# A change to a kernel

A Trainium2 kernel in raw Bass. Each change is traced through the code before it is run; then its result is given, and at the end why.

## The inputs

From the reference program:

~~~python
D_MODEL = 2048
BATCH = 1
SEQ = 256
DEPTH = 1
PLE_DIM = 256
EPS = 1e-6
N_HEADS_MLA = 16
Q_LORA = 512
KV_LORA = 512
QK_NOPE = 128
QK_ROPE = 64
V_DIM = 128
QK_DIM = QK_NOPE + QK_ROPE
ROPE_THETA = 10000.0
Q_BLOCK = 128
SSM_EXPAND = 2
D_INNER = SSM_EXPAND * D_MODEL
SSM_HEADDIM = 64
N_HEADS_SSM = D_INNER // SSM_HEADDIM
SSM_GROUPS = 8
HEADS_PER_GROUP = N_HEADS_SSM // SSM_GROUPS
D_STATE = 128
CONV_WIDTH = 4
CHUNK = 256
CONV_DIM = D_INNER + 2 * SSM_GROUPS * D_STATE
D_FF = ((8 * D_MODEL // 3 + 255) // 256) * 256
IN_SPLITS = (Q_LORA, KV_LORA, QK_ROPE, D_INNER, CONV_DIM, N_HEADS_SSM, D_MODEL, D_MODEL)
D_IN_PROJ = Q_LORA + KV_LORA + QK_ROPE + D_INNER + CONV_DIM + N_HEADS_SSM + 2 * D_MODEL
kernel_name = "hybrid_mla_ssd_gated_block"
~~~

The reference program's inputs, by name, type and shape:

~~~text
x: float32 [1, 256, 2048]
p: float32 [1, 1, 256, 256]
positions: int32 [1, 256]
mix_norm_pre: float32 [1, 2048]
mix_norm_post: float32 [1, 2048]
w_in: float32 [1, 2048, 15488]
q_norm: float32 [1, 512]
w_uq: float32 [1, 512, 3072]
kv_norm: float32 [1, 512]
w_ukv: float32 [1, 512, 4096]
conv_w: float32 [1, 4, 6144]
conv_b: float32 [1, 6144]
dt_bias: float32 [1, 64]
a_log: float32 [1, 64]
d_skip: float32 [1, 64]
ssm_norm: float32 [1, 4096]
w_attn_o: float32 [1, 2048, 2048]
w_ssm_o: float32 [1, 4096, 2048]
w_out: float32 [1, 2048, 2048]
ffn_norm_pre: float32 [1, 2048]
ffn_norm_post: float32 [1, 2048]
w_gate: float32 [1, 2048, 5632]
w_up: float32 [1, 2048, 5632]
w_down: float32 [1, 5632, 2048]
ple_norm_pre: float32 [1, 2048]
ple_norm_post: float32 [1, 2048]
w_ple_gate: float32 [1, 2048, 2048]
w_ple: float32 [1, 256, 2048]
~~~

## The kernel

This version passes the check below. Parts that the changes do not touch are left out, as marked.

~~~python
from contextlib import ExitStack
import numpy as np
import concourse.bass as bass
from concourse import mybir
F32 = mybir.dt.float32
F32R = mybir.dt.float32r
I32 = mybir.dt.int32
ALU = mybir.AluOpType
ACT = mybir.ActivationFunctionType
D_MODEL, SEQ, PLE_DIM, EPS = 2048, 256, 256, 1e-6
HEADS, Q_LORA, KV_LORA, NOPE, ROPE, VDIM = 16, 512, 512, 128, 64, 128
QK = NOPE + ROPE
SCALE = float(QK) ** -0.5
THETA = 10000.0
D_INNER, GROUPS, STATE, PDIM = 4096, 8, 128, 64
HEADS_SSM = D_INNER // PDIM
# ... lines 17 to 23 left out
C_X = C_Z + D_INNER
C_B = C_X + D_INNER
C_DT = C_X + CONV_DIM
C_GA = C_DT + HEADS_SSM
C_GS = C_GA + D_MODEL
P = 128
KT = D_MODEL // P
NEG = -1.0e30
# ... lines 32 to 38 stand in the diff
    "at": (4, 8),
    "ao": (8, 8),
    "wo": (8, 4),
# ... lines 42 to 60 left out
def build(nc, x, p_in, positions, mix_norm_pre, mix_norm_post, w_in, q_norm, w_uq, kv_norm, w_ukv,
# ... lines 62 to 64 left out
    V, S, T = nc.vector, nc.scalar, nc.tensor
# ... lines 66 to 74 left out
    END = H0 + 16384
# ... lines 76 to 86 left out
    cst = const("cst", [P, 384])
    ident, tri, ones, tri_ones = cst[:, 0:128], cst[:, 128:256], cst[:, 256:384], cst[:, 128:384]
# ... lines 89 to 97 left out
    kr, r_q, r_kv = keep[:, 0, :], keep[:, 1, :], keep[:, 2, :]
# ... lines 99 to 103 left out
    raw = at("raw", [P, RING, CHUNK], RAW0)
    whi = at("whi", [P, RING, CHUNK], HI0, F32R)
    wlo = at("wlo", [P, RING, CHUNK], LO0, F32R)
    u = at("u", [P, KT, 2, SEQ], U0, F32R)
    g = at("g", [P, 44, 2, SEQ], G0, F32R)
    m = at("m", [P, KT, SEQ], T0)
# ... lines 110 to 120 stand in the diff
    dsk = prep("dsk", [P, HEADS_SSM])
    d_xb, d_e, d_r, d_s, d_s2, d_q, da = (prep(n, [P, 2, HEADS_SSM])
                                          for n in ("d_xb", "d_e", "d_r", "d_s", "d_s2", "d_q", "da"))
    cumt = prep("cumt", [HEADS_SSM, SEQ])
    ssm = region(T0, END)
    acc_q = ssm("acc_q", [P, 2, SEQ])
    rs = ssm("rs", [P, 3, SEQ])
# ... lines 128 to 172 left out
    psum = nc.alloc_psum_tensor("acc", [P, 8, 512], F32)
    def bank(b):
        return psum[:, b, :]
# ... lines 176 to 180 left out
    def sem(name):
        if name not in names:
            names[name] = nc.alloc_semaphore(name)
        return names[name]
    raw_in = [sem(f"raw_in{i}") for i in range(RING)]
    w_in4 = w_in.rearrange("(q t p) n -> q p t n", t=4, p=P)
# ... lines 187 to 193 left out
    w_dn = w_down.rearrange("(t p) n -> p t n", p=P)
    w_pg4 = w_ple_gate.rearrange("(q t p) n -> q p t n", t=4, p=P)
# ... lines 196 to 206 stand in the diff
            if q == 0:
                return [w_in4[k][:, :, ds(it * STATE + first, STATE)] for first in (C_B, C_B + GROUPS * STATE)]
            first_col = {1: C_X, 2: C_X + 256, 3: C_Z, 4: C_Z + 256}[q]
            return [w_in4[k][:, :, ds(it * 512 + first_col, 256)]]
        if phase == "cq":
            q, k = divmod(c, 4)
            return [w_in4[k][:, :, 256 * q:256 * q + 256]]
        if phase == "so":
            if c < 4:
                return [w_in4[c][:, :, ds(it * 256 + C_GS, 256)]]
            return [w_so4[c - 4][:, :, ds(it * 256, 256)]]
        if phase == "at":
            if c < 2:
                return [w_uq2[c][:, :, ds(it * (2 * QK) + first, n)]
                        for first, n in ((0, NOPE), (QK, NOPE), (NOPE, ROPE), (QK + NOPE, ROPE))]
            return [w_ukv4[:, :, ds(it * 512 + 256 * hd + NOPE * (c - 2), NOPE)] for hd in range(2)]
        if phase == "ao":
            if c < 4:
                return [w_in4[c][:, :, ds(it * 256 + C_GA, 256)]]
            return [w_ao4[c - 4][:, :, ds(it * 256, 256)]]
        if phase == "wo":
            q, k = divmod(c, 4)
            return [w_wo4[k][:, :, ds(it * 512 + 256 * q, 256)]]
        if phase == "ff":
            return [(w_g4 if c < 4 else w_u4)[c % 4][:, :, ds(it * 256, 256)]]
        if phase == "dn":
            q, k = divmod(c, 12)
            return [w_dn[:, DN_AT[k]:DN_AT[k] + DN_KT[k], ds(it * 512 + 256 * q, 256)]]
        if phase == "pl":
            return [w_pl2[:, :, 512 * c:512 * c + 512]]
# ... lines 237 to 244 stand in the diff
        if phase == "dn":
            return DN_KT[c % 12] * 256
# ... lines 247 to 253 stand in the diff
        n = n + GROUPS
        if phase == "cq" or phase == "so":
            return n
        more = 3 if c % RING < 2 else 1
        return n + more * (it + 1) if phase == "at" else n + more * PHASES["at"][1]
    ctx = ExitStack()
    block = ctx.enter_context(nc.Block())
    @block.sync
# ... lines 262 to 271 stand in the diff
        sp.dma_start(rows[0:48, 1, :], conv_b.rearrange("(t p) -> t p", p=P)).then_inc(sem("rows_in"), 16)
        sp.dma_start(rows[48:80, 1, :], ssm_norm.rearrange("(t p) -> t p", p=P)).then_inc(sem("rows_in"), 16)
        for i in range(2):
            sp.dma_start(rows[0:96, 2 + i, :],
                         conv_w[2 * i:2 * i + 2, :].rearrange("a (t p) -> (a t) p", p=P)) \
                .then_inc(sem("rows_in"), 16)
# ... lines 278 to 287 stand in the diff
                o = 0
                for src in parts:
# ... lines 290 to 297 stand in the diff
                with sp.Fori(first, its) as it:
                    for c_ in range(per):
                        load(it, c_)
        out_view = out.rearrange("(b p) d -> p b d", p=P)
        for q in range(4):
            sp.wait_ge(sem("ot_ready"), 2 * q + 2)
            sp.dma_start(out_view[:, :, 512 * q:512 * q + 512],
                         ot[:, :, 512 * q:512 * q + 512]).then_inc(sem("out_done"), 16)
        sp.wait_ge(sem("out_done"), 64)
    @block.gpsimd
    def _(pool):
# ... lines 309 to 321 left out
        pool.wait_ge(sem("ssm_lo"), GROUPS + CREDIT["ssm_lo"])
# ... lines 323 to 331 left out
    def _(pe):
        for name, n in CREDIT.items():
            pe.sem_inc(sem(name), n)
        def mm3(o, wh, wl, xh, xl, start, stop):
            T.matmul(o, wh, xh, start=start, stop=False, skip_group_check=True)
            T.matmul(o, wh, xl, start=False, stop=False, skip_group_check=True)
            return T.matmul(o, wl, xh, start=False, stop=stop, skip_group_check=True)
        def begin(phase, it, c):
            pe.wait_ge(sem("lo_ready"), num(phase, it, c) + 1)
        def ring(c, n):
            slot = c % RING
            return (whi[:, slot, :].rearrange("p (t n) -> p t n", n=n),
                    wlo[:, slot, :].rearrange("p (t n) -> p t n", n=n))
        def chunk(phase, it, c, banks, src, kts, start, stop, cols=256):
            begin(phase, it, c)
            wh, wl = ring(c, cols)
            for i, b in enumerate(banks):
                for j, kt in enumerate(kts):
                    if phase in ("ff", "dn"):
                        T.matmul(bank(b), wh[:, j, i * P:i * P + P], src[:, kt, :, :].rearrange("p a s -> p (a s)"),
                                 start=start and j == 0, stop=False, skip_group_check=True)
                        last = T.matmul(bank(b)[:, 0:SEQ], wl[:, j, i * P:i * P + P], src[:, kt, 0, :],
                                        start=False, stop=stop and j == len(kts) - 1, skip_group_check=True)
                        continue
                    last = mm3(bank(b)[:, 0:SEQ], wh[:, j, i * P:i * P + P], wl[:, j, i * P:i * P + P],
                               src[:, kt, 0, :], src[:, kt, 1, :],
                               start and j == 0, stop and j == len(kts) - 1)
            last.then_inc(sem("chunk_done"), 1)
        def group(phase, it, c0, banks, src, k0=0, n=4, after=None):
            for i in range(n):
# ... lines 362 to 367 stand in the diff
        for i, n in enumerate((V_KEEP, 80, 96, 96)):
# ... lines 369 to 398 stand in the diff
            T.matmul(bank(6)[:, 0:64], tri, da[:, 0, :], start=True, stop=True)
            T.matmul(bank(6)[:, 64:128], ones, da[:, 0, :], start=True, stop=False)
            T.matmul(bank(6)[:, 64:128], tri, da[:, 1, :], start=False, stop=True).then_inc(sem("cum_mm"), 1)
            T.matmul(bank(7)[0:64, 0:SEQ], da[:, 0, :], tri_ones, start=True, stop=False)
            T.matmul(bank(7)[0:64, P:SEQ], da[:, 1, :], tri, start=False, stop=True).then_inc(sem("cum_mm"), 1)
        def ssd_step(it, c_):
# ... lines 405 to 409 left out
            if c_ in (0, 3):
                blk = c_ // 3
                if blk:
                    pe.wait_ge(sem("cbm_ev"), it)
                for t in range(4):
                    last = T.transpose(bank(7 - blk)[:, t * P:t * P + P], xs[:, t, blk * P:blk * P + P], ident)
                last.then_inc(sem("xtr_mm"), 1)
            if c_ in (5, 7, 9, 11):
# ... lines 418 to 425 left out
                T.matmul(bank(b)[:, 0:256], xdt[:, 0, p, 0:128], ea[:, 0:256], start=True, stop=False,
                         skip_group_check=True)
                T.matmul(bank(b)[:, 128:256], xdt[:, 1, p, 0:128], ea[:, 256:384], start=False, stop=False,
                         skip_group_check=True)
                T.matmul(bank(b)[:, 128:256], xdt[:, 1, p, 64:192], eb[:, 256:384], start=False, stop=False,
                         skip_group_check=True)
                T.matmul(bank(b)[:, 0:256], xdt[:, 0, p, 64:192], eb[:, 0:256], start=False, stop=True,
                             skip_group_check=True).then_inc(sem("y_mm"), 1)
            if c_ == 14:
                pe.wait_ge(sem("sq_ready"), it)
# ... lines 436 to 462 stand in the diff
        ssm_group(0)
        with pe.Fori(1, GROUPS) as it:
            ssm_group(it)
        for c_ in range(16):
            q, k = divmod(c_, 4)
            banks = ((4, 5), (0, 1), (2, 3), (4, 5))[q]
            if k == 0 and q == 0:
                pe.wait_ge(sem("conv_done"), GROUPS * 6 - 4)
            if k == 0 and q in (1, 2):
                pe.wait_ge(sem("z_act"), GROUPS)
# ... lines 473 to 476 left out
        def so_iter(it, after=None):
# ... lines 478 to 480 left out
            if isinstance(it, int):
                pe.wait_ge(sem("ssm_lo"), GROUPS + CREDIT["ssm_lo"])
            group("so", it, 4, (2, 3), g, n=8)
        def norms_qkv(i):
            if i == 3:
                pe.wait_ge(sem("accq"), ACCQ[4])
                for k in range(2):
                    pe.wait_ge(sem("ms"), GROUPS)
# ... lines 489 to 495 left out
        T.matmul(bank(4)[:, SEQ:2 * SEQ], dupk, kr[0:64, :], start=True, stop=True).then_inc(sem("krot_mm"), 1)
        pe.wait_ge(sem("rkv_ready"), 1)
        for blk in range(2):
            last = T.transpose(bank(5)[:, blk * P:blk * P + P], r_kv[:, blk * P:blk * P + P], ident)
        last.then_inc(sem("rkvt_mm"), 1)
        with pe.Fori(1, 8) as it:
            so_iter(it)
        def attn_rot(it):
# ... lines 504 to 508 left out
            T.matmul(bank(6)[:, 0:SEQ], rotm, qp[:, :], start=True, stop=True).then_inc(sem("rot_mm"), 1)
        def attn_scores(it):
# ... lines 511 to 516 left out
            for hd in range(2):
                for q, o, n in ((0, 0, 128), (1, 128, 256)):
                    t = slice(q * P, q * P + P)
                    T.matmul(bank(4 + hd)[:, o:o + n], qn[:, hd, t], kn[:, hd, 0:n], start=True, stop=False)
                    last = T.matmul(bank(4 + hd)[:, o:o + n], qr[:, hd, t], kpe[:, 0:n], start=False, stop=True)
                last.then_inc(sem("scores_mm"), 1)
        def attn_turn(it):
            for hd in range(2):
# ... lines 525 to 530 left out
                for j in range(3):
                    last = T.transpose(bank(6 + hd)[:, j * P:j * P + P], sc[:, hd, j * P:j * P + P], ident)
                last.then_inc(sem("pt_mm"), 1)
        def attn_values(it):
# ... lines 535 to 541 left out
            last.then_inc(sem("av_mm"), 1)
# ... lines 543 to 594 left out
        for c_ in range(4):
# ... lines 596 to 599 left out
        def ao_iter(it, after=None):
# ... lines 601 to 624 left out
        def two_groups(phase, it, src, k0, free, after=None, gate=None):
# ... lines 626 to 634 left out
        def in_turns(phase, step):
            for c_ in range(8):
                k, q = divmod(c_, 2)
                if q == 0:
                    for j in (2 * k, 2 * k + 1):
# ... lines 640 to 644 left out
                        last.then_inc(sem("hss_mm"), 1)
                    pe.wait_ge(sem("u_lo"), KT * (step + 1) + 4 * k + 4)
# ... lines 647 to 649 left out
        def x_again(c_):
            if c_ in (0, 1, 4, 5):
# ... lines 652 to 655 left out
                for b in (4 + 2 * (i % 2), 5 + 2 * (i % 2)):
# ... lines 657 to 659 left out
                    for k in range(2):
                        for blk in range(2):
                            last = T.transpose(bank(b)[:, k * SEQ + blk * P:k * SEQ + blk * P + P],
                                               x_tok2[:, blk, (kt + k) * P:(kt + k) * P + P], ident)
                    last.then_inc(sem("ht_mm"), 1)
# ... lines 665 to 667 left out
        def ss_total(phase, acc, sq_t, b):
# ... lines 669 to 672 left out
            for k in range(2):
                last = T.matmul(bank(b)[:, 0:SEQ], ones, sq_t[:, k, :], start=False, stop=k == 1,
                                skip_group_check=True)
            last.then_inc(sem("tot_mm"), 1)
# ... lines 677 to 689 left out
        def dn_iter(it):
            for c_ in range(24):
# ... lines 692 to 696 left out
                if isinstance(it, int) and c_ == 12:
                    pe.wait_ge(sem("p_in"), 16)
                    for i in range(2):
                        for blk in range(2):
                            last = T.transpose(bank(4)[:, i * SEQ + blk * P:i * SEQ + blk * P + P],
                                               p_tok[:, blk, i * P:i * P + P], ident)
                    last.then_inc(sem("pt8_mm"), 1)
# ... lines 704 to 712 left out
        for c_ in range(4):
# ... lines 714 to 727 left out
        for j in range(8):
# ... lines 729 to 731 left out
            for blk in range(2):
                for k in range(2):
                    last = T.transpose(bank(j)[:, blk * SEQ + k * P:blk * SEQ + k * P + P],
                                       h[:, 2 * j + k, blk * P:blk * P + P], ident)
# ... lines 736 to 745 stand in the diff
            act.wait_ge(sem("chunk_done"), num(phase, it, c_last) + 1)
        def rstd(src, tmp, name, n):
            act.wait_ge(sem(name + "_ms"), n)
# ... lines 749 to 761 stand in the diff
            for k in range(2):
# ... lines 763 to 772 stand in the diff
                                 scale=gp_main[:, 18 + t:19 + t], bias=gp_main[:, 24 + t:25 + t]) \
                                     .then_inc(sem("conv_acc"), 1)
# ... lines 775 to 791 stand in the diff
        def ssm_side(it, c_):
            if c_ == 2:
                group_end("ssm", it - 1, 19)
                act.wait_ge(sem("ssm_lo"), it - 1 + CREDIT["ssm_lo"])
                S.activation(z[:, :, :], psum[:, 0:4, 0:SEQ], ACT.Silu).then_inc(sem("z_act"), 1)
            if c_ in (5, 6, 9, 11):
                p = (5, 6, 9, 11).index(c_)
# ... lines 799 to 801 left out
            if c_ == 14:
                act.wait_ge(sem("yz"), it * 4)
                S.activation(sq[:, :, :], z[:, :, :], ACT.Square).then_inc(sem("sq_ready"), 1)
            if c_ == 18:
# ... lines 806 to 808 left out
                S.activation(rs[:, 1, :], rs[:, 1, :], ACT.Exp, scale=-0.5).then_inc(sem("r0"), 1)
                act.wait_ge(sem("yn"), it * 4)
# ... lines 811 to 824 stand in the diff
        with act.Fori(1, GROUPS) as it:
            for c_ in range(20):
                split("ssm", it, c_)
                ssm_side(it, c_)
                ssm_main(it, c_)
        def split_c(q):
# ... lines 831 to 839 left out
            S.activation(sqc, psum[:, b:b + 2, 0:SEQ], ACT.Square).then_inc(sem("c_sq"), 1)
        for c_ in range(20):
# ... lines 842 to 849 left out
        for c_ in range(4, 12):
            split("so", 0, c_)
            if c_ == 5:
# ... lines 853 to 855 left out
                for k, r in ((0, r_q), (1, r_kv)):
                    act.wait_ge(sem("qkv_ln"), k + 1)
                    S.activation(r, r, ACT.Exp, scale=-0.5).then_inc(sem("qkv_r0"), 1)
            if c_ == 6:
                act.wait_ge(sem("ssm_lo"), GROUPS + CREDIT["ssm_lo"])
# ... lines 861 to 870 left out
        def attn_side(it, c_):
            later = not (isinstance(it, int) and it == 1)
            if c_ == 0 and later:
                for hd in range(2):
# ... lines 875 to 877 left out
                    S.activation(pt[:, hd, :], bank(6 + hd)[:, 0:384], ACT.Copy).then_inc(sem("pt_ev"), 1)
            if c_ == 1 and later:
                act.wait_ge(sem("av_mm"), it - 1)
                S.activation(g[:, bass.ds(it * 2 - 4, 2), 0, :], bank(7).rearrange("p (a s) -> p a s", a=2),
                             ACT.Copy).then_inc(sem("o_hi"), 1)
            if c_ == 3 and not (isinstance(it, int) and it > 8):
                for hd in range(2):
                    for q, o, n in ((0, 0, 128), (1, 128, 256)):
                        act.wait_ge(sem("smax"), it * 2 - 1 + hd)
                        S.activation(sc[:, hd, o:o + n], sc[:, hd, o:o + n], ACT.Exp,
                                     bias=nm[:, hd, q:q + 1], scale=SCALE,
                                     accum_out=ls[:, hd, q:q + 1]).then_inc(sem("pexp"), 1)
        for c_ in range(4):
            split("at", 0, c_)
        for c_ in range(4):
# ... lines 893 to 902 left out
        def ao_hi(it):
            act.wait_ge(sem("mixed"), it)
            S.activation(g[:, bass.ds(it * 2 + 14, 2), 0, :], prod[:, :, :], ACT.Copy).then_inc(sem("ao_hi"), 1)
        for c_ in range(8):
# ... lines 907 to 934 left out
        def h_copy(n):
            act.wait_ge(sem("ht_mm"), n + 1)
            b = (4, 5, 6, 7)[n % 4]
            S.activation(h[:, 2 * n:2 * n + 2, :], bank(b)[:, :], ACT.Copy).then_inc(sem("h_ev"), 1)
        for c_ in range(8):
# ... lines 940 to 947 left out
        for c_ in range(4):
# ... lines 949 to 973 left out
        def gate_half(it, c_last, b):
            group_end("ff", it, c_last)
            S.activation(gx[:, :, :], psum[:, b:b + 2, SEQ:2 * SEQ], ACT.Copy).then_inc(sem("gx_cp"), 1)
# ... lines 977 to 979 left out
        def ff_side(it, c_):
            if c_ == 2:
                group_end("ff", it - 1, 7)
                S.activation(ux[:, :, :], psum[:, 2:4, SEQ:2 * SEQ], ACT.Copy).then_inc(sem("ux_cp"), 1)
            if c_ == 3:
                act.wait_ge(sem("ff_prod"), it)
                S.activation(g[:, bass.ds(it * 2 - 2, 2), 0, :], fu[:, :, :], ACT.Copy).then_inc(sem("ff_hi"), 1)
# ... lines 987 to 990 left out
        for c_ in range(8):
# ... lines 992 to 1002 left out
        def dn_half(k, last_chunk, b):
            group_end("dn", *last_chunk)
            S.activation(dx[:, :, :], psum[:, b:b + 2, SEQ:2 * SEQ], ACT.Copy).then_inc(sem("dx_cp"), 1)
        def dn_square(k, tile):
            act.wait_ge(sem("dn_acc"), k + CREDIT["dn_acc"])
            act.wait_ge(sem("dn_cp"), k + 1 + CREDIT["dn_cp"])
            S.activation(sq_d[:, :, :], m[:, bass.ds(tile, 2), :], ACT.Square).then_inc(sem("dn_sq"), 1)
# ... lines 1010 to 1019 left out
        for c_ in range(24):
# ... lines 1021 to 1032 left out
        for c_ in range(4):
# ... lines 1034 to 1037 left out
        def ee_out(n):
            act.wait_ge(sem("chunk_done"), BASE["pl"] + n + 1)
            S.activation(ee[:, 4 * n:4 * n + 4, :], psum[:, 4:8, 0:SEQ], ACT.Copy).then_inc(sem("ee_ev"), 1)
# ... lines 1041 to 1050 left out
        def pg_side(k, last_chunk, b, c_, tile):
# ... lines 1052 to 1054 left out
            else:
                act.wait_ge(sem("pg_e"), k + 1)
                act.wait_ge(sem("pg_acc"), k + CREDIT["pg_acc"])
                S.activation(sq_n[:, 0, :, :], ee[:, bass.ds(tile, 2), :], ACT.Square).then_inc(sem("pg_sq"), 1)
# ... lines 1059 to 1063 left out
        for c_ in range(8):
# ... lines 1065 to 1076 left out
        rstd(keep[:, 0, :], keep[:, 1, :], "tot", 3)
        for j in range(8):
            act.wait_ge(sem("ot_mm"), j + 1)
            S.activation(ot[:, :, 2 * j * P:2 * j * P + 2 * P],
                             bank(j)[:, :].rearrange("p (b n) -> p b n", b=2), ACT.Copy) \
                                 .then_inc(sem("ot_ready"), 1)
# ... lines 1083 to 1089 stand in the diff
        def group_end(phase, it, c_last):
            dve.wait_ge(sem("chunk_done"), num(phase, it, c_last) + 1)
        def both(r):
            return r.unsqueeze(1).to_broadcast([P, 2, SEQ])
        steps = [0]
        def link(ins):
            steps[0] += 1
            ins.then_inc(sem("dve_step"), 1)
            dve.wait_ge(sem("dve_step"), steps[0])
        def newton(ms, r0, tmp, final, dst=None):
            link(V.tensor_tensor(tmp, r0, r0, ALU.mult))
            link(V.scalar_tensor_tensor(tmp, tmp, -0.5, ms, ALU.mult, ALU.mult))
            ins = V.scalar_tensor_tensor(tmp if dst is None else dst, tmp, 1.5, r0, ALU.add, ALU.mult)
            if final:
# ... lines 1104 to 1116 stand in the diff
        V.tensor_copy(pv[:, :], pv_all[:, 0:V_KEEP]).then_inc(sem("pv_kept"), 1)
        for b in range(8):
            dve.wait_ge(sem("u_hi"), 2 * b + 2)
            for k in range(2):
                kt = 2 * b + k
                V.scalar_tensor_tensor(u[:, kt, 1, :], bank(b)[:, k * SEQ:k * SEQ + SEQ],
# ... lines 1123 to 1130 stand in the diff
        V.tensor_copy(gp_taps[:, :, :, 0:4], taps[:, :, 0:32].rearrange("p a (g t) -> p a g t", t=4))
        for i in range(2):
            V.tensor_copy(gp_taps[:, :, :, 4 + i], taps[:, :, 32 + 8 * i:40 + 8 * i])
# ... lines 1134 to 1138 left out
        for i in range(2):
            half = slice(64 * i, 64 * i + 64)
            last = V.tensor_copy(gp_all[half, :, 34:38],
                                 dsk[half, :].rearrange("p (g t i) -> p g t i", t=4, i=2)[:, :, :, i])
            if i == 0:
                link(last)
        last.then_inc(sem("gp_all"), 1)
        dve.wait_ge(sem("gp_all"), 1)
# ... lines 1147 to 1153 stand in the diff
            link(V.tensor_scalar(d_r[:, :, :], d_e[:, :, :], 2.0, None, ALU.add))
            link(V.reciprocal(d_r[:, :, :], d_r[:, :, :]))
            link(V.tensor_tensor(d_s[:, :, :], d_e[:, :, :], d_r[:, :, :], ALU.mult))
            link(V.tensor_tensor(d_s2[:, :, :], d_s[:, :, :], d_s[:, :, :], ALU.mult))
            link(V.tensor_scalar(d_q[:, :, :], d_s2[:, :, :], 2.0 / 15, None, ALU.mult))
# ... lines 1159 to 1166 left out
        def conv_rest(it, pair, tiles, banks):
            for k, a in enumerate((2, 1, 0)):
                for i, (t, b) in enumerate(zip(tiles, banks)):
                    if k == 0:
                        dve.wait_ge(sem("conv_acc"), it * 6 + (2 * pair + i + 1))
                    else:
                        dve.wait_ge(sem("conv_tap"), it * 12 + (4 * pair + 2 * (k - 1) + i + 1))
                    sh = 3 - a
                    ins = V.scalar_tensor_tensor(xs[:, t, sh:SEQ], bank(b)[:, 0:SEQ - sh],
                                                 gp_main[:, 6 * a + t:6 * a + t + 1], xs[:, t, sh:SEQ],
# ... lines 1177 to 1192 stand in the diff
            for hd in (2 * p, 2 * p + 1):
                if hd >= 4:
                    dve.wait_ge(sem("y_mm"), it * 4 - 4 + (hd - 4) // 2 + 1)
                for blk, o, n in ((0, 0, 256), (1, 256, 128)):
                    V.tensor_scalar(e[:, hd % 4, o:o + n], cumb[:, hd, SEQ - n:SEQ], cum_g[:, blk, hd:hd + 1],
# ... lines 1198 to 1202 left out
        def x_dt(it, blk):
            dve.wait_ge(sem("xtr_mm"), it * 2 - 1 + blk)
# ... lines 1205 to 1208 left out
        def y_gate(it, p):
# ... lines 1210 to 1212 left out
            V.scalar_tensor_tensor(yb[:, p % 2, :], xs[:, p, :], gp_side[:, 4 + p:5 + p],
                                       bank(7 - p % 2)[:, 0:SEQ], ALU.mult, ALU.add).then_inc(sem("y_skip"), 1)
            dve.wait_ge(sem("y_skip"), it * 4 - 3 + p)
            V.tensor_tensor(z[:, p, :], z[:, p, :], yb[:, p % 2, :], ALU.mult).then_inc(sem("yz"), 1)
        def ssm_side(it, c_):
# ... lines 1218 to 1272 left out
            if c_ == 19:
                dve.wait_ge(sem("ssm_hi"), it)
                tiles = bass.ds(it * 4 - 4, 4)
                V.tensor_tensor(g[:, tiles, 1, :], z[:, :, :], g[:, tiles, 0, :].bitcast(F32), ALU.subtract) \
# ... lines 1277 to 1288 stand in the diff
                dve.wait_ge(sem("cumt_ev"), 1)
        with dve.Fori(1, GROUPS) as it:
            for c_ in range(20):
                split("ssm", it, c_)
                ssm_side(it, c_)
                ssm_main(it, c_)
        def split_c(q):
# ... lines 1296 to 1304 left out
            if q % 2 == 0:
                V.tensor_tensor(acc, sqc[:, 0, :], sqc[:, 1, :], ALU.add).then_inc(sem("accq"), 1)
            else:
                V.tensor_tensor(acc, acc, sqc[:, 0, :], ALU.add).then_inc(sem("accq"), 1)
                dve.wait_ge(sem("accq"), ACCQ[q] + 1)
                V.tensor_tensor(acc, acc, sqc[:, 1, :], ALU.add).then_inc(sem("accq"), 1)
        for c_ in range(20):
# ... lines 1312 to 1334 left out
        for c_ in range(4, 12):
# ... lines 1336 to 1431 left out
        for c_ in range(4):
# ... lines 1433 to 1446 left out
        for c_ in range(4):
# ... lines 1448 to 1469 left out
        for c_ in range(8):
# ... lines 1471 to 1490 left out
        for c_ in range(8):
# ... lines 1492 to 1504 left out
        for c_ in range(4):
# ... lines 1506 to 1512 left out
        def residual(step, src, w_post, w_next, extra=None):
# ... lines 1514 to 1530 left out
                        .then_inc(sem("u_lo"), 1)
# ... lines 1532 to 1572 left out
        for c_ in range(8):
# ... lines 1574 to 1596 left out
        for c_ in range(24):
# ... lines 1598 to 1611 left out
        for c_ in range(4):
# ... lines 1613 to 1641 left out
        for c_ in range(8):
# ... lines 1643 to 1657 left out
        for c_ in (0, 2, 3):
# ... lines 1659 to 1697 left out
~~~

## The check

Each version is built for the chip and then run in the instruction-level simulator with its race detector on. The run must end, and the outputs must be finite and agree with the reference within bounds. A version can fail by a data race, a semaphore race, a deadlock, NaN or inf, wrong values, a read of memory that it has not written, or a refusal by the build. The simulator fills memory that was never written with NaN and refuses most reads of bytes that still belong to an earlier tile.

## Change 1, to the kernel above

~~~diff
--- before.py
+++ after.py
@@ -32,7 +32,7 @@
 RING = 4
 CHUNK = 1024
 PHASES = {
-    "kr": (4, 1),
+    "bc": (4, 1),
     "ssm": (20, 8),
     "cq": (16, 1),
     "so": (12, 8),
@@ -110,11 +110,11 @@
     h = at("h", [P, KT, SEQ], H0)
     first = region(G0, G0 + 32 * 2048)
     x_tok = first("x_tok", [P, 2, D_MODEL])
-    xn_tok = first("xn_tok", [P, 2, D_MODEL])
     sq_tok = first("sq_tok", [P, D_MODEL])
+    dg = first("dg", [P, 2, P])
     rows = first("rows", [P, 4, P])
     pv_all = first("pv_all", [P, V_ALL])
-    st0 = first("st0", [P, 8])
+    st0 = first("st0", [P, 2, 8])
     prep = region(G0 + 32 * 2048, G0 + 36 * 2048)
     dtb = prep("dtb", [P, HEADS_SSM])
     alog = prep("alog", [P, HEADS_SSM])
@@ -196,11 +196,15 @@
     w_pl2 = w_ple.rearrange("(t p) n -> p t n", p=P)
     D_IN = w_in.shape[1]
     TURNS = ("ff", "pg")
+    def rope_dt(phase, it, c):
+        return phase == "ssm" and isinstance(it, int) and it == 0 and c < 4
     def source(phase, it, c):
         ds = bass.ds
         if phase in TURNS and isinstance(it, int):
             c = c % 2 * 4 + c // 2
-        if phase == "kr":
+        if phase == "bc":
+            return [w_in4[c][:, :, first:first + STATE] for first in (C_B, C_B + GROUPS * STATE)]
+        if rope_dt(phase, it, c):
             return [w_in4[c][:, :, first:first + 64] for first in (C_KR, C_DT)]
         if phase == "ssm":
             q, k = divmod(c, 4)
@@ -237,8 +241,8 @@
         q, k = divmod(c, 4)
         return [w_pg4[k][:, :, ds(it * 512 + 256 * q, 256)]]
     FIRST_COLUMN = {"so": (4,), "at": (0, 2), "ao": (4,), "wo": (0,), "ff": (0, 4), "dn": (0,), "pg": (0,)}
-    def width(phase, c):
-        if phase == "kr":
+    def width(phase, it, c):
+        if rope_dt(phase, it, c):
             return 4 * P
         if phase == "at" and c < 2:
             return 2 * 2 * QK
@@ -247,7 +251,7 @@
         return CHUNK
     def loads(phase, it, c):
         n = it * (PHASES[phase][0] // RING) + (BASE[phase] // RING + c // RING + 2)
-        if phase == "kr":
+        if phase == "bc":
             return n
         if phase == "ssm":
             return n + (it + 1)
@@ -262,10 +266,13 @@
     def _(sp):
         x_view = x.rearrange("(b p) d -> b p d", p=P)
         for b in range(2):
-            sp.dma_start(x_tok[:, b, :], x_view[b]).then_inc(sem(f"x_in{b}"), 16)
-        sp.dma_start(cst[:, :], cst_in).then_inc(sem("cst_in"), 16)
-        vec = [(mix_norm_pre, 16, 0), (mix_norm_post, 16, 16), (ffn_norm_pre, 16, 32), (ffn_norm_post, 16, 48),
-               (ple_norm_pre, 16, 64), (ple_norm_post, 16, 80), (q_norm, 4, 96), (kv_norm, 4, 100)]
+            for i in range(2):
+                cols = slice(1024 * i, 1024 * i + 1024)
+                sp.dma_start(x_tok[:, b, cols], x_view[b][:, cols]).then_inc(sem(f"x_in{b}{i}"), 16)
+        for src, o in zip(source("bc", 0, 0), (0, STATE)):
+            sp.dma_start(raw[:, 0, :].rearrange("p (t n) -> p t n", t=4)[:, :, o:o + STATE], src) \
+                .then_inc(raw_in[0], 16)
+        vec = [(ffn_norm_pre, 16, 32), (ffn_norm_post, 16, 48), (ple_norm_pre, 16, 64), (ple_norm_post, 16, 80)]
         for v, n, at_row in vec:
             sp.dma_start(rows[at_row:at_row + n, 0, :], v.rearrange("(t p) -> t p", p=P)) \
                 .then_inc(sem("rows_in"), 16)
@@ -278,10 +285,10 @@
         for phase, (per, its) in PHASES.items():
             def load(it, c):
                 slot = c % RING
-                w = width(phase, c)
+                w = width(phase, it, c)
                 parts = source(phase, it, c)
                 dst = raw[:, slot, 0:w].rearrange("p (t n) -> p t n", t=parts[0].shape[1])
-                if phase != "kr":
+                if phase != "bc":
                     sp.wait_ge(sem("lo_ready"), num(phase, it, c) - RING + 1)
                     if c in FIRST_COLUMN.get(phase, ()):
                         sp.sem_inc(sem("slot_free"), 1)
@@ -290,8 +297,8 @@
                     sp.dma_start(dst[:, :, o:o + src.shape[2]], src).then_inc(raw_in[slot], 16)
                     o += src.shape[2]
             first = 0
-            if its == 1 or phase in TURNS:
-                for c_ in range(per):
+            if its == 1 or phase in TURNS or phase == "ssm":
+                for c_ in range(1 if phase == "bc" else 0, per):
                     load(0, c_)
                 first = 1
             if its > 1:
@@ -362,6 +369,17 @@
                 chunk(phase, it, c0 + i, banks, src, range(k0 + 4 * i, k0 + 4 * i + 4), i == 0, i == n - 1)
                 if after:
                     after(i)
+        def x_transposed(b, blk):
+            for k in range(2):
+                kt = 2 * b + k
+                last = T.matmul(bank(b)[:, k * SEQ + blk * P:k * SEQ + blk * P + P],
+                                x_tok[:, blk, kt * P:kt * P + P], dg[:, blk, :], start=True, stop=True,
+                                skip_group_check=True)
+            if blk:
+                last.then_inc(sem("xt_mm"), 1)
+        pe.wait_ge(sem("dg_ready"), 1)
+        for b in range(7):
+            x_transposed(b, 0)
         pe.wait_ge(sem("cst_in"), 16)
         pe.wait_ge(sem("rows_in"), 12 * 16)
         at_col = 0
@@ -369,30 +387,27 @@
             last = T.transpose(bank(7)[:, at_col:at_col + n], rows[0:n, i, :], cst[0:n, 0:n])
             at_col += n
         last.then_inc(sem("pv_mm"), 1)
-        for b in range(8):
-            if b == 0:
-                pe.wait_ge(sem("xn_ready"), 2)
-            if b == 7:
-                pe.wait_ge(sem("pv_ev"), 1)
-            for k in range(2):
-                for blk in range(2):
-                    kt = 2 * b + k
-                    last = T.transpose(bank(b)[:, k * SEQ + blk * P:k * SEQ + blk * P + P],
-                                       xn_tok[:, blk, kt * P:kt * P + P], ident)
-            last.then_inc(sem("xt_mm"), 1)
+        pe.wait_ge(sem("dg_ready"), 2)
+        for b in range(7):
+            x_transposed(b, 1)
+        pe.wait_ge(sem("pv_ev"), 1)
+        x_transposed(7, 0)
+        x_transposed(7, 1)
         for c_ in range(4):
-            begin("kr", 0, c_)
-            pe.wait_ge(sem("u_lo"), max(6, 4 * c_ + 4))
+            pe.wait_ge(sem("u_lo"), 4 * c_ + 4)
+            chunk("bc", 0, c_, (0, 1), u, range(4 * c_, 4 * c_ + 4), c_ == 0, c_ == 3)
+        def rope_dt_chunk(c_):
+            begin("ssm", 0, c_)
             wh, wl = ring(c_, 128)
             for j in range(4):
                 kt = 4 * c_ + j
-                last = mm3(bank(0)[:, 0:SEQ], wh[:, j, :], wl[:, j, :], u[:, kt, 0, :], u[:, kt, 1, :],
+                last = mm3(bank(6)[:, 0:SEQ], wh[:, j, :], wl[:, j, :], u[:, kt, 0, :], u[:, kt, 1, :],
                            kt == 0, kt == KT - 1)
             last.then_inc(sem("chunk_done"), 1)
         def dt_by_tokens():
             pe.wait_ge(sem("kr_ev"), 1)
             for blk in range(2):
-                last = T.transpose(bank(1 + blk)[:, 0:64], kr[64:P, blk * P:blk * P + P], cst[64:P, 64:P])
+                last = T.transpose(bank(7)[:, 64 * blk:64 * blk + 64], kr[64:P, blk * P:blk * P + P], cst[64:P, 64:P])
             last.then_inc(sem("dt_mm"), 1)
         def cum_sums():
             pe.wait_ge(sem("da_ready"), 1)
@@ -436,27 +451,28 @@
                 for t in range(4):
                     last = T.matmul(bank(7)[:, 0:256], ones, sq[:, t, :], start=t == 0, stop=t == 3)
                 last.then_inc(sem("ss_mm"), 1)
+        head_banks = ((6, 6), (4, 5), (2, 3), (0, 1), (2, 3))
         def ssm_group(it):
             head = isinstance(it, int)
             for c_ in range(20):
                 q, k = divmod(c_, 4)
-                banks = ((4, 5), (0, 1), (2, 3), (0, 1), (2, 3))[q]
+                banks = (head_banks if head else ((4, 5), (0, 1), (2, 3), (0, 1), (2, 3)))[q]
                 if k == 0:
                     if q == 0 and not head:
                         pe.wait_ge(sem("conv_done"), it * 6 - 4)
-                    if q == 1 and head:
-                        pe.wait_ge(sem("kr_ev"), 1)
-                        pe.wait_ge(sem("dt_xb"), 2)
                     if q in (1, 2) and not head:
                         pe.wait_ge(sem("z_act"), it)
                     if q == 3:
                         pe.wait_ge(sem("conv_done"), it * 6 + 4)
                     if q == 4:
                         pe.wait_ge(sem("conv_done"), it * 6 + 6)
+                if head and q == 0:
+                    rope_dt_chunk(c_)
+                    continue
                 chunk("ssm", it, c_, banks, u, range(4 * k, 4 * k + 4), k == 0, k == 3)
-                if head and c_ == 0:
+                if head and c_ == 5:
                     dt_by_tokens()
-                if head and c_ == 11:
+                if head and c_ == 13:
                     cum_sums()
                 if not head:
                     ssd_step(it, c_)
@@ -736,10 +752,15 @@
             last.then_inc(sem("ot_mm"), 1)
     @block.scalar
     def _(act):
+        S.preload_act_table_set("natural_log_exp_and_others")
+        act.dma_start(cst[:, :], cst_in).then_inc(sem("cst_in"), 16)
+        for v, n, at_row in ((mix_norm_pre, 16, 0), (mix_norm_post, 16, 16), (q_norm, 4, 96), (kv_norm, 4, 100)):
+            act.dma_start(rows[at_row:at_row + n, 0, :], v.rearrange("(t p) -> t p", p=P)) \
+                .then_inc(sem("rows_in"), 16)
         def split(phase, it, c):
-            slot, w = c % RING, width(phase, c)
+            slot, w = c % RING, width(phase, it, c)
             act.wait_ge(raw_in[slot], loads(phase, it, c) * 16)
-            if phase != "kr":
+            if phase != "bc":
                 act.wait_ge(sem("chunk_done"), num(phase, it, c) - RING + 1)
             S.activation(whi[:, slot, 0:w], raw[:, slot, 0:w], ACT.Copy).then_inc(sem("hi_ready"), 1)
         def group_end(phase, it, c_last):
@@ -749,13 +770,16 @@
             S.activation(tmp, src, ACT.Ln).then_inc(sem(name + "_ln"), 1)
             act.wait_ge(sem(name + "_ln"), n)
             S.activation(tmp, tmp, ACT.Exp, scale=-0.5).then_inc(sem(name + "_r0"), 1)
-        for b in range(2):
-            act.wait_ge(sem(f"x_in{b}"), 16)
-            S.activation(sq_tok[:, :], x_tok[:, b, :], ACT.Square, accum_out=st0[:, b:b + 1]) \
+        def x_square(b):
+            act.wait_ge(sem(f"x_in{b}0"), 16)
+            if b:
+                act.wait_ge(sem("x_ssq"), 1)
+            S.activation(sq_tok[:, 0:1024], x_tok[:, b, 0:1024], ACT.Square, accum_out=st0[:, b, 0:1]) \
                 .then_inc(sem("x_ssq"), 1)
-            if b == 0:
-                act.wait_ge(sem("x_ssq"), 1)
-        rstd(st0[:, 2:4], st0[:, 4:6], "x", 1)
+        x_square(0)
+        rstd(st0[:, 0, 2:3], st0[:, 0, 3:4], "x", 1)
+        x_square(1)
+        rstd(st0[:, 1, 2:3], st0[:, 1, 3:4], "x", 2)
         act.wait_ge(sem("pv_ev"), 1)
         for b in range(8):
             act.wait_ge(sem("xt_mm"), b + 1)
@@ -763,10 +787,8 @@
                 kt = 2 * b + k
                 S.activation(u[:, kt, 0, :], bank(b)[:, k * SEQ:k * SEQ + SEQ], ACT.Identity,
                                  scale=pv_all[:, V_MIXPRE + kt:V_MIXPRE + kt + 1]).then_inc(sem("u_hi"), 1)
-            if b in (1, 3, 5, 6):
-                split("kr", 0, (1, 3, 5, 6).index(b))
-        group_end("kr", 0, 3)
-        S.activation(kr, bank(0)[:, 0:SEQ], ACT.Copy).then_inc(sem("kr_ev"), 1)
+            if b in (0, 2, 4, 6):
+                split("bc", 0, b // 2)
         def conv_first(it, tiles, banks):
             for t, b in zip(tiles, banks):
                 S.activation(xs[:, t, :], bank(b)[:, 0:SEQ], ACT.Identity,
@@ -775,17 +797,17 @@
         def ssm_main(it, c_):
             head = isinstance(it, int)
             if c_ == 6:
-                group_end("ssm", it, 3)
+                group_end(*(("bc", 0, 3) if head else ("ssm", it, 3)))
                 act.wait_ge(sem("gpm"), it + 1)
                 if not head:
                     act.wait_ge(sem("cb_mm"), it)
-                conv_first(it, (4, 5), (4, 5))
+                conv_first(it, (4, 5), (0, 1) if head else (4, 5))
             if c_ in (10, 14):
                 i = (c_ - 10) // 4
                 group_end("ssm", it, 7 + 4 * i)
                 if not head:
                     act.wait_ge(sem("y_skip"), it * 4 + (2 * i - 2))
-                conv_first(it, (2 * i, 2 * i + 1), (2 * i, 2 * i + 1))
+                conv_first(it, (2 * i, 2 * i + 1), (4, 5) if head and i == 0 else (2 * i, 2 * i + 1))
             if c_ == 19:
                 act.wait_ge(sem("conv_done"), it * 6 + 6)
                 S.activation(xs[:, :, :], xs[:, :, :], ACT.Silu).then_inc(sem("xs_act"), 1)
@@ -811,14 +833,17 @@
                 S.activation(g[:, bass.ds(it * 4 - 4, 4), 0, :], z[:, :, :], ACT.Copy).then_inc(sem("ssm_hi"), 1)
         for c_ in range(20):
             split("ssm", 0, c_)
-            if c_ == 2:
+            if c_ == 7:
+                group_end("ssm", 0, 3)
+                S.activation(kr, bank(6)[:, 0:SEQ], ACT.Copy).then_inc(sem("kr_ev"), 1)
+            if c_ == 10:
                 act.wait_ge(sem("dt_xb"), 2)
                 S.activation(d_e[:, :, :], d_xb[:, :, :], ACT.Abs).then_inc(sem("dt_abs"), 1)
                 act.wait_ge(sem("heads_in"), 48)
                 S.activation(alog[:, :], alog[:, :], ACT.Exp).then_inc(sem("a_exp"), 1)
                 act.wait_ge(sem("dt_abs"), 1)
                 S.activation(d_e[:, :, :], d_e[:, :, :], ACT.Exp, scale=-1.0).then_inc(sem("dt_exp"), 1)
-            if c_ == 15:
+            if c_ == 17:
                 act.wait_ge(sem("cum_mm"), 2)
                 S.activation(cumt[:, :], bank(7)[0:64, 0:SEQ], ACT.Copy).then_inc(sem("cumt_ev"), 1)
             ssm_main(0, c_)
@@ -1083,7 +1108,7 @@
     @block.vector
     def _(dve):
         def split(phase, it, c):
-            slot, w = c % RING, width(phase, c)
+            slot, w = c % RING, width(phase, it, c)
             dve.wait_ge(sem("hi_ready"), num(phase, it, c) + 1)
             V.tensor_tensor(wlo[:, slot, 0:w], raw[:, slot, 0:w], whi[:, slot, 0:w].bitcast(F32), ALU.subtract) \
                 .then_inc(sem("lo_ready"), 1)
@@ -1104,13 +1129,19 @@
                 ins.then_inc(sem(final), 1)
             else:
                 link(ins)
-        dve.wait_ge(sem("x_ssq"), 2)
-        V.tensor_scalar(st0[:, 2:4], st0[:, 0:2], 1.0 / D_MODEL, EPS, ALU.mult, ALU.add).then_inc(sem("x_ms"), 1)
-        dve.wait_ge(sem("x_r0"), 1)
-        newton(st0[:, 2:4], st0[:, 4:6], st0[:, 6:8], None)
         for b in range(2):
-            V.tensor_scalar(xn_tok[:, b, :], x_tok[:, b, :], st0[:, 6 + b:7 + b], None, ALU.mult) \
-                .then_inc(sem("xn_ready"), 1)
+            dve.wait_ge(sem(f"x_in{b}1"), 16)
+            link(V.tensor_tensor_reduce(out=sq_tok[:, 1024:2048], in0=x_tok[:, b, 1024:2048],
+                                        in1=x_tok[:, b, 1024:2048], scale=1.0, scalar=EPS * D_MODEL,
+                                        op0=ALU.mult, op1=ALU.add, accum_out=st0[:, b, 1:2]))
+            dve.wait_ge(sem("x_ssq"), b + 1)
+            V.tensor_scalar(st0[:, b, 2:3], st0[:, b, 0:1], st0[:, b, 1:2], 1.0 / D_MODEL, ALU.add, ALU.mult) \
+                .then_inc(sem("x_ms"), 1)
+            dve.wait_ge(sem("x_r0"), b + 1)
+            newton(st0[:, b, 2:3], st0[:, b, 3:4], st0[:, b, 4:5], None)
+            if b == 0:
+                dve.wait_ge(sem("cst_in"), 16)
+            V.tensor_scalar(dg[:, b, :], ident, st0[:, b, 4:5], None, ALU.mult).then_inc(sem("dg_ready"), 1)
         dve.wait_ge(sem("pv_mm"), 1)
         V.tensor_copy(pv_all[:, :], bank(7)[:, 0:V_ALL]).then_inc(sem("pv_ev"), 1)
         dve.wait_ge(sem("pv_ev"), 1)
@@ -1123,8 +1154,8 @@
                                            pv_all[:, V_MIXPRE + kt:V_MIXPRE + kt + 1],
                                            u[:, kt, 0, :].bitcast(F32), ALU.mult, ALU.subtract) \
                                                .then_inc(sem("u_lo"), 1)
-            if b in (2, 4, 6, 7):
-                split("kr", 0, (2, 4, 6, 7).index(b))
+            if b in (0, 2, 4, 6):
+                split("bc", 0, b // 2)
         link(V.memset(xdt[:, :, :, 64:128], 0.0))
         taps = pv_all[:, V_TAP:V_ALL].rearrange("p (a n) -> p a n", a=4)
         gp_taps = gp_all[:, :, 0:24].rearrange("p g (a t) -> p a g t", t=6)
@@ -1147,7 +1178,7 @@
         def prepare_dt():
             dve.wait_ge(sem("dt_mm"), 1)
             for blk in range(2):
-                V.tensor_tensor(d_xb[:, blk, :], bank(1 + blk)[:, 0:64], dtb[:, :], ALU.add) \
+                V.tensor_tensor(d_xb[:, blk, :], bank(7)[:, 64 * blk:64 * blk + 64], dtb[:, :], ALU.add) \
                     .then_inc(sem("dt_xb"), 1)
         def softplus():
             dve.wait_ge(sem("dt_exp"), 1)
@@ -1177,16 +1208,17 @@
                                                  ALU.mult, ALU.add)
                     ins.then_inc(sem("conv_done" if k == 2 else "conv_tap"), 1)
         def ssm_main(it, c_):
+            head = isinstance(it, int)
             if c_ == 0:
-                if not isinstance(it, int):
+                if not head:
                     dve.wait_ge(sem("conv_acc"), it * 6)
                 V.tensor_copy(gp_main[:, :], gp_all[:, bass.ds(it, 1), 0:30].rearrange("p a n -> p (a n)")) \
                     .then_inc(sem("gpm"), 1)
                 dve.wait_ge(sem("gpm"), it + 1)
             if c_ == 7:
-                conv_rest(it, 0, (4, 5), (4, 5))
+                conv_rest(it, 0, (4, 5), (0, 1) if head else (4, 5))
             if c_ == 11:
-                conv_rest(it, 1, (0, 1), (0, 1))
+                conv_rest(it, 1, (0, 1), (4, 5) if head else (0, 1))
             if c_ == 15:
                 conv_rest(it, 2, (2, 3), (2, 3))
         def decays(it, p):
@@ -1277,12 +1309,12 @@
                     .then_inc(sem("ssm_lo"), 1)
         for c_ in range(20):
             split("ssm", 0, c_)
-            if c_ == 1:
+            if c_ == 9:
                 prepare_dt()
-            if c_ == 4:
+            if c_ == 12:
                 softplus()
             ssm_main(0, c_)
-            if c_ == 15:
+            if c_ == 17:
                 dve.wait_ge(sem("cum_mm"), 1)
                 V.tensor_copy(cum_tok[:, :, :].rearrange("p b h -> p (b h)"), bank(6)[:, 0:128]) \
                     .then_inc(sem("cum_ev"), 1)
~~~

### Trace

1. Hunks in order.
- PHASES: "kr" becomes "bc", still (4, 1).
- Region `first`: `xn_tok` out, `dg` [P,2,P] in, `st0` becomes [P,2,8].
- `source`: "bc" loads B/C columns in two parts; ssm it 0, c<4 loads rope/dt columns.
- `width` takes `it`.
- `loads`: renamed phase.
- SP: x in four DMAs (`x_in00`..`x_in11`), bc chunk 0 hoisted, `cst` and four vectors leave.
- SP `load`: bc skips c=0; ssm it 0 unrolled.
- PE: `x_transposed` matmuls against `dg`, banks 0-7.
- PE: bc chunks into banks 0,1; rope/dt into bank 6; dt transposes into bank 7.
- PE `ssm_group`: `head_banks`; `kr_ev`, `dt_xb` waits removed; `dt_by_tokens` at c_ 5, `cum_sums` at 13.
- ACT: table preload, five DMAs, `x_square`, `rstd` twice, splits at b 0,2,4,6.
- ACT `ssm_main`: head banks; `kr` copy at 7, dt at 10, `cumt` at 17.
- DVE: `tensor_tensor_reduce`, `dg`, splits, `prepare_dt` from bank 7, `conv_rest` banks, steps at 9, 12, 17.

2. Ring counts. Chunks: bc 0-3, ssm it 0 4-23. `loads("bc",0,c)` = 0+0+0+2 = 2, and bc has two parts per slot: 32. `loads("ssm",0,c<4)` = 1+0+2+1 = 4: two bc parts plus two rope parts, 64. At c=4: 1+1+2+1 = 5. Slot 0's hoisted pair replaces the skipped `load(0,0)`. `rows_in`: SP 4+2+2 = 8, ACT 4, total 12, matching `12 * 16`. Counts agree.

3. Start. PE waits `dg_ready` 1; DVE reaches it after `x_in01`, `x_ssq` 1 (behind `x_in00`), `x_r0` 1 and `cst_in`, so block 0 of `x_tok` is landed in both halves; block 1 likewise with `dg_ready` 2. `sq_tok` halves: ACT writes 0:1024, DVE 1024:2048; the repeats are ordered by `x_ssq` 1 and `link`. `rstd` with n=2 waits `x_ms` 2, `x_ln` 2. Mean square: (a + b + EPS·D)/D, correct if `scalar` seeds the reduction; the Trainium skill does not say. Each `x_transposed` matmul is its own start/stop group: per the Trainium skill, "PSUM — Partial Sum Buffer", `first_mm` clears bits, not data, so block 0's columns survive. Bank 7 is rewritten only after `pv_ev`.

4. bc chunks overwrite banks 0,1 after `u_lo` 4, which is DVE done with b=0,1, each behind `u_hi`. Closed. Rope chunk 0 writes bank 6 after PE waited `u_lo` 16 at bc c_=3. ACT split at b=0 and DVE split at b=0 wait only on DMA and `hi_ready` 1: no cycle.

5. Liveness in ssm it 0. ACT `split(c)` needs `chunk_done` ≥ num−3 = c+1. PE after chunk c=5 (global 9) waits `kr_ev`. ACT gives it at c_=7 after `split(7)` (needs 8: chunks 0-7) and `group_end("ssm",0,3)` (8); `raw` for c=7 needs `lo_ready` 8. All are met before PE blocks. DVE `prepare_dt` at 9 follows `split(9)`, which needs ACT `split(9)`, `chunk_done` 10: done before PE blocked. PE after c=13 waits `da_ready`: DVE c_=12 needs ACT `split(12)` (13) and `dt_exp` from ACT c_=10, which needs `dt_xb` 2 from DVE 9. At c_=12 PE waits `conv_done` 4: DVE c_=11 needs `conv_acc` 3, 4 from ACT c_=10 (`group_end` 7 = 12, chunks to c=7) and `split(11)` (12). At c_=16 `conv_done` 6: DVE 15, ACT `split(15)` needs 16. ACT and DVE at 17 wait `cum_mm`, given after c=13; `split(17)` needs 18, i.e. c=13. No deadlock.

6. Banks in the head. q1 writes 4,5 and q2 writes 2,3, last read before `u_lo` 16. q3 writes 0,1 after `conv_done` 4, covering pair 0's reads of 0,1 (ACT reads precede through `conv_acc`). q4 writes 2,3 after `conv_done` 6. it 1 q0 writes 4,5 after `conv_done` it·6−4 = 2, which alone would not cover pair 1's reads of 4,5, but PE already waited for 6 at c_=16. `ssm_side` reads z from banks 0:4, where q3, q4 still put it. Tiles: bc → xs 4,5; q1 → xs 0,1 from banks (4,5) on both ACT and DVE. Consistent.

7. Bank 6: rope result read by ACT (`kr_ev`), rewritten by `cum_sums` after PE's `kr_ev` wait. Bank 7: dt transposes, DVE read, `cum_sums` behind `da_ready`, which descends from `dt_xb` 2. `xs` for the head: ACT `conv_first` c_=6 waits `gpm` 1. ACT reads bank 6 at c_=7 while PE writes 4,5. At c_=17 DVE reads bank 6, ACT bank 7; PE's later writes (`ssd_step` c_=0 to bank 7) have waits in lines left out.

8. `dtb` read in `prepare_dt`: no `heads_in` wait printed there; DVE's earlier use of `dsk` has its wait left out. Moving later only helps.

9. Semaphore thresholds under changed order. `pe.wait_ge(sem("u_lo"), 4 * c_ + 4)` replaces `max(6, ...)`; single in-order incrementer, fine. `raw_in[slot]`: wait 32 with only two DMAs in flight; the rope pair is issued after `lo_ready` ≥ 4+c−4+1 = c+1, so after the split. `raw_in` for ssm c≥4 similarly. `rows_in` has two issuing engines but is waited only at the full 192. `chunk_done`: increments in PE order.

10. `slot_free` increments and FIRST_COLUMN have no ssm entry, so unrolling ssm it 0 on SP adds none. `sp.Fori(first, its)` now starts at 1, where `rope_dt` is false as `it` is not an int. Calls such as `split("ssm", GROUPS…)` do not exist; `ssm_side` with int `it` uses "cq"/"so" splits. `width` callers: SP, ACT, DVE all updated; DN branch unchanged.

11. Aliasing. `dg`, `x_tok`, `sq_tok` lie in G0, under `g`; first `g` write is `ssm_hi` in it 1, long after. The region shrinks: 16 KiB out, 1 KiB in. `raw` hoisted DMA shape: [p,4,128] into t=4 view, n=256, offsets 0,128, same as `load`. bc `chunk` uses `ring(c,256)`: bank 0 gets B, bank 1 C.

12. Operands. `matmul` with both operands fp32 SBUF, as `ones`/`sq` already are. `tensor_scalar` with two fp32 pointer scalars: `st0[:,b,0:1]` input, `st0[:,b,1:2]` pointer, immediate second; legal. `newton` reads `ms` written by the DVE `tensor_scalar` with `x_ms`; DVE waits `x_r0`, downstream of it through ACT. `newton`'s last result is `link`ed before `dg` reads it. `accum_out` of the reduce is `link`ed. In the printed lines `tensor_tensor_reduce` and `preload_act_table_set` appear only in the change; whether the builder accepts them cannot be read from the printed lines.

13. ACT `kr` copy at c_=7 writes `keep[:,0,:]`; `ident`, used by PE `dt_by_tokens` as `cst[64:P,64:P]`, is behind PE's `cst_in` wait. In the u loop DVE at b reads bank b after `u_hi` 2b+2 while ACT has moved to b+1, and PE writes other banks: bank b block 1 is complete before `xt_mm` b+1. DVE reading bank 7 (`pv_mm`) while PE writes banks 0-6: disjoint.

14. No fault was followed to a failure. The riskiest access is it 1's write to banks 4,5 under a `conv_done` 2 wait, closed by `pe.wait_ge(sem("conv_done"), it * 6 + 6)` in the head. Residual risk lies in the two builder calls of step 12 and the precision of the diagonal matmul. The forecast is a pass.

Verdict before the run: it passes the check (chance of passing: 70 in 100).

### Result

The version passed the check.

## Why change 1 passed

A near version failed with a data race:

~~~text
PsumBankConflict: PSUM bank conflict (core 0): PE WRITE(acc) and the earlier DVE READ(acc) both use PSUM bank 5, partitions 0-31, and nothing orders them: the earlier instruction is DVE instruction #31 and engine PE is only synchronized with DVE instructions through #30.
[cut]
~~~

From that version to this one (the hunks that bear on the fault; 9 others are left out):

~~~diff
--- before.py
+++ after.py
@@ -395,6 +395,6 @@
         x_transposed(7, 1)
         for c_ in range(4):
-            pe.wait_ge(sem("u_lo"), max(11, 4 * c_ + 4))
-            chunk("bc", 0, c_, (4, 5), u, range(4 * c_, 4 * c_ + 4), c_ == 0, c_ == 3)
+            pe.wait_ge(sem("u_lo"), 4 * c_ + 4)
+            chunk("bc", 0, c_, (0, 1), u, range(4 * c_, 4 * c_ + 4), c_ == 0, c_ == 3)
         def rope_dt_chunk(c_):
             begin("ssm", 0, c_)
~~~

The tightest place is the first "bc" chunk: PE writes into PSUM banks that DVE has just read to build `u`. DVE increments `u_lo` once per `k`, twice per bank, so bank b is free at 2b+2. This version writes banks `(0, 1)` behind `pe.wait_ge(sem("u_lo"), 4 * c_ + 4)`. At `c_` 0 that is 4, which covers both reads of bank 0 and both of bank 1, with no slack.

The near version wrote banks `(4, 5)` behind `max(11, 4 * c_ + 4)`, which is 11 at `c_` 0. The reads of bank 5 give increments 11 and 12, so 12 was needed. The message shows that gap of one: bank 5, PE synchronized through DVE #30, the read at #31. Instruction #31 is likely the `k` = 1 read, `bank(b)[:, k * SEQ:k * SEQ + SEQ]`, columns 256:512, while `mm3` writes `bank(b)[:, 0:SEQ]`.

The columns are disjoint, but the rule goes by bank. The Trainium skill, "PSUM — Partial Sum Buffer", states that two engines on one bank and 32-partition quadrant collide even at different columns, and the message applies the same rule. A wait for 12 on banks 4 and 5 was not run.

On a chip. No chip run of this version is shown, and a pass in the simulator leaves that open.

The trace in hindsight. Step 4 decided it: `u_lo` 4 means DVE is done with banks 0 and 1. Step 14 ranked a different access as the riskiest; the near run points at step 4's wait.

Step 12 is false in "two fp32 pointer scalars": the `tensor_scalar` has one, `st0[:, b, 1:2]`, plus the immediate `1.0 / D_MODEL`.

The result settles, in the build and the simulator only, that `tensor_tensor_reduce` and `preload_act_table_set` are accepted and that the matmul against `dg` stays within bounds.

Several steps rested on left-out lines: step 5 (`da_ready`), step 7 (`da_ready`, the waits of `ssd_step`), step 8 (`heads_in`), step 10 (the calls of `ssm_side`) and step 11 (the first write of `g`).

To carry over. When a matmul group moves to other PSUM banks, count the reader's increments per bank and check that PE's wait reaches the last read of each bank written, including reads of columns that the matmul does not touch.
